# A modulated layer: sparse attention, recurrent branch and PEER feed-forward

A Trainium2 kernel in raw Bass, and a series of changes to it. Each change is traced through the code, then its result is given.

The kernel runs one layer over 256 tokens, with every engine programmed by hand and ordered by semaphores. The sync engine streams projection weights through `ring` in pieces of four row blocks. The Pool engine loads the modulation weights through the four slots of `aring`, where DVE sums most pieces into `partial` and PE multiplies the pieces of `ADA_PE`. PE works through the list `JOBS`, each job using one of four PSUM bank pairs (`JOB_AT[name] % NPAIR`): `psum_full` counts finished jobs, `psum_freed` counts the copies made by ACT and by DVE, and `start_job` waits until the job four places back has been copied out. Buffers such as `sm`, `small` and `uT` serve several phases in turn, so each new tenant relies on a wait that covers the readers of the last one.

## The inputs

The reference program's inputs, by name, type and shape:

~~~text
x: float32 [1, 256, 2048]
c: float32 [1, 2048]
positions: int32 [1, 256]
w_ada: float32 [1, 2048, 12288]
b_ada: float32 [1, 12288]
w_in: float32 [1, 2048, 6224]
conv_w: float32 [1, 4, 1024]
conv_b: float32 [1, 1024]
w_rg_a: float32 [1, 8, 128, 128]
b_rg_a: float32 [1, 1024]
w_rg_x: float32 [1, 8, 128, 128]
b_rg_x: float32 [1, 1024]
lru_lambda: float32 [1, 1024]
k_idx_g: float32 [1, 64]
w_out: float32 [1, 2048, 2048]
ln1_g: float32 [1, 2048]
ln1_b: float32 [1, 2048]
w_pq: float32 [1, 2048, 2048]
peer_sub_keys: float32 [1, 8, 2, 128, 128]
peer_u: float32 [1, 16384, 2048]
peer_v: float32 [1, 16384, 2048]
ln2_g: float32 [1, 2048]
ln2_b: float32 [1, 2048]
~~~

## The kernel

This version passes the check below. Parts that the changes do not touch are left out, as marked.

~~~python
from contextlib import ExitStack
import numpy as np
import concourse.bass as bass
from concourse import mybir
ALU = mybir.AluOpType
ACT = mybir.ActivationFunctionType
AX = mybir.AxisListType
F32 = mybir.dt.float32
I32 = mybir.dt.int32
U32 = mybir.dt.uint32
P = 128
SEQ = 256
TB = SEQ // P
D = 2048
KT = D // P
D_LRU = 1024
NLT = D_LRU // P
CONV_W = 4
NH, HD = 8, 128
NI, ID = 16, 64
CHUNK = 64
TOPK = 64
D_IN = 2 * D_LRU + 3 * NH * HD + NI * ID + ID + NI
COL_Q, COL_QI, COL_KI = 2 * D_LRU, 2 * D_LRU + 3 * NH * HD, 2 * D_LRU + 3 * NH * HD + NI * ID
NT = D_IN - COL_Q
T_Q, T_K, T_V, T_QI, T_KI, T_WI = 0, 1024, 2048, 3072, 4096, 4160
PH, NK, PK = 8, 128, 16
EPS = 1e-5
ALPHA = 2.0 ** 0.25
ROPE_THETA = 500000.0
RA, RI = 16, 8
NF = RA + RI
NEG = -1.0e30
TAKEN = -3.0e38
PIECE_K = 4
NPIECE = KT // PIECE_K
CW = 512
RING = 3
ARING = 4
NGR = 8
FIRST_SLOT = RING
NPAIR = 4
DVE_ROWS = (2, 5, 8, 11)
PE_ROWS = tuple(k for k in range(PK) if k not in DVE_ROWS)
NPE = len(PE_ROWS)
NDIAG = 8
LO, HI = 0, 1
SH1, SC1, GT1, SH2, SC2, GT2 = range(6)
CHUNKS = [(w, c) for w, n in (("qi", 2), ("xl", 2), ("gl", 2), ("q", 2), ("k", 2), ("v", 2), ("wo", 4), ("pq", 4))
          for c in range(n)]
ADA = [(g, half) for g in (SH1, SC1, GT1, SC2, SH2, GT2) for half in range(2)]
ADA_PE = (1, 3)
PAIR_PIECES = 2 * NPIECE
_dve = [(i, n) for i in range(len(ADA)) if i not in ADA_PE for n in range(PAIR_PIECES)]
_pe = [(i, n) for i in ADA_PE for n in range(PAIR_PIECES)]
ADA_PIECES = [piece for both in zip(_dve, _pe) for piece in both] + _dve[len(_pe):]
ADA_POS = {piece: n for n, piece in enumerate(ADA_PIECES)}
_pairs = [i for i in range(len(ADA)) if i not in ADA_PE]
ADA_SLOT = {i: n % 2 for n, i in enumerate(_pairs)}
ADA_BEFORE = {i: _pairs[n - 2] for n, i in enumerate(_pairs) if n >= 2}
JOBS = [("par", 0, "dve"), ("row", 0, "act"), ("row", 1, "act")] + [("zt", i, "act") for i in range(4)]
JOBS += [("ada", 0, "dve"), ("ada", 1, "dve"), ("row", 2, "act"), ("row", 3, "act"), ("par", 1, "dve")]
JOBS += [("ada", 2, "dve"), ("ada", 3, "dve")]
JOBS += [("qi", 0, "act"), ("kiwi", 0, "act"), ("qi", 1, "act"), ("ada", 4, "dve"), ("xl", 0, "act")]
JOBS += [("kit", 0, "act"), ("qit", 0, "act"), ("qit", 1, "act"), ("ada", 5, "dve"), ("xl", 1, "act"), ("ada", 6, "dve")]
JOBS += [("lg", i, "act") for i in range(6)]
JOBS += [("gl", 0, "act"), ("gl", 1, "act")] + [("gate", i, "act") for i in range(4)]
JOBS += [("ada", 7, "dve"), ("q", 0, "act"), ("ada", 8, "dve"), ("q", 1, "act"), ("ada", 9, "dve"), ("k", 0, "act"), ("ada", 10, "dve")]
JOBS += [("k", 1, "act"), ("v", 0, "act"), ("ada", 11, "dve")]
JOBS += [("qt", 0, "act"), ("qt", 1, "act"), ("kt", 0, "act"), ("kt", 1, "act")]
# ... lines 71 to 80 left out
JOB_AT = {(kind, i): n for n, (kind, i, _) in enumerate(JOBS)}
JOB_ENG = [e for _, _, e in JOBS]
BC_SEEN = [i for k, i, _ in JOBS if k == "bc"]
PAR_C, PAR_BADA = 0, KT
PAR_CW, PAR_CB, PAR_BA, PAR_BX, PAR_LAM = 112, 144, 152, 160, 168
NPAR = 176
UNITS = [(0, 0, 8, P), (1, 0, 4, SEQ), (1, 4, 4, SEQ)]
LG_UNITS = [(0, 0, 8, P), (0, 8, 8, P)] + [(1, 4 * i, 4, SEQ) for i in range(4)]
class Steps:
    def __init__(self, eng, sem):
        self.eng, self.sem, self.n = eng, sem, 0
    def mark(self, ins):
        ins.then_inc(self.sem, 1)
        self.n += 1
    def settle(self):
        self.eng.wait_ge(self.sem, self.n)
    def restart(self):
        self.settle()
        self.eng.sem_clear(self.sem)
        self.n = 0
    def seq(self, ins):
        self.mark(ins)
        self.settle()
def lg_col(j, n, keys):
    return ((j % 2) * (n // 2) + j // 2) * keys
def take(eng, sem):
    eng.wait_ge(sem, 1)
    eng.sem_clear(sem)
def build_layer(nc, x, c, positions, w_ada, b_ada, w_in, conv_w, conv_b, w_rg_a, b_rg_a, w_rg_x, b_rg_x,
                lru_lambda, k_idx_g, w_out, ln1_g, ln1_b, w_pq, peer_sub_keys, peer_u, peer_v, ln2_g, ln2_b, out):
    ctx = ExitStack()
    with ctx:
        def sb(name, shape, dt=F32):
            return ctx.enter_context(nc.sbuf_tensor(name, shape, dt))
        def sem(name):
            return ctx.enter_context(nc.semaphore(name))
# ... lines 117 to 135 left out
        PT = work[2].rearrange("p (u n) -> p u n", u=2)
# ... lines 137 to 151 left out
        cand = small[:, 0:256].rearrange("p (a c) -> p a c", a=PK)
        onehot = small[:, 256:512].rearrange("p (a c) -> p a c", a=PK)
        stage = small[:, 512:768].rearrange("p (a n) -> p a n", a=2)
        ident = sb("ident", [P, P])
        ones = sb("ones", [P, P])
        diag = sm[:, :, 512:1024].rearrange("p u (k n) -> p u k n", k=4)
        vec_diag = [uT[:, 8 * i:8 * i + 8, :].rearrange("p (h u n) t -> p h u (n t)", h=2, u=2)
                    .rearrange("p h u (k m) -> p h u k m", k=4) for i in range(2)]
        zeros = sm[:, 0, 0:512]
        ada_row = [v[0:1, :].rearrange("p (c n) -> p c n", c=2) for v in (sm[:, 0, :], small)]
        late = [w.rearrange("p (k n) -> p k n", k=PIECE_K) for w in work[2:5]]
        paramA, paramB = sm[:, 0, 0:P], sm[:, 1, 0:P]
        parT = sb("parT", [P, NPAR])
        sT = sb("sT", [P, KT])
        mod = sb("mod", [P, 6 * KT])
        pos_i = sb("pos_i", [P, TB], I32)
# ... lines 168 to 202 left out
        ps = ctx.enter_context(nc.psum_tensor("ps", [P, NPAIR, 1024], F32))
        def scores_of(u):
            return sm[:, u, :] if u < 2 else work[1][:, 0:1024]
# ... lines 206 to 266 left out
        SRC = {"qi": (w_in, COL_QI), "q": (w_in, COL_Q), "k": (w_in, COL_Q + 1024), "v": (w_in, COL_Q + 2048),
# ... lines 268 to 270 left out
        LATE = (len(CHUNKS) - 4) * NPIECE + RING
        def piece_place(n):
            if n < LATE:
                return ring[:, n % RING], piece_landed[n % RING], n // RING + 1
            n -= LATE
            return late[n % RING], late_landed[n % RING], n // RING + 1
        def await_piece_used(eng, n):
            if n % NPIECE == NPIECE - 1:
                await_job(eng, CHUNKS[n // NPIECE])
            else:
                eng.wait_ge(pieces_used, n - n // NPIECE + 1)
        def await_ada_used(eng, n):
            on_pe = [i in ADA_PE for i, _ in ADA_PIECES[0:n + 1]]
            used = on_pe.count(on_pe[n])
            if on_pe[n] and used % NPIECE == 0:
                await_job(eng, ("row", used // NPIECE - 1))
            elif on_pe[n]:
                eng.wait_ge(ada_multiplied, used - used // NPIECE)
            else:
                eng.wait_ge(ada_summed, used)
        def slot_of(k):
            return (k + FIRST_SLOT) % NGR
        def diag_of(vec, i):
            return diag if vec == GT2 else vec_diag[(GT1, SC2, SH2).index(vec) % 2][:, i]
        def bank(name):
            return ps[:, JOB_AT[name] % NPAIR, :]
        def await_job(eng, name):
            eng.wait_ge(psum_full, JOB_AT[name] + 1)
        def await_taken(eng, name):
            n = JOB_AT[name]
            eng.wait_ge(psum_freed[JOB_ENG[n]], JOB_ENG[0:n + 1].count(JOB_ENG[n]))
        block = ctx.enter_context(nc.Block())
        @block.sync
        def _(sp_):
            for b in range(TB):
                sp_.dma_start(xres[:, b, :], x[0, b * P:(b + 1) * P, :]).then_inc(x_landed[b], 16)
            await_ada_used(sp_, 2 * 2 * PAIR_PIECES - ARING)
            n = 0
            for kind, col in CHUNKS:
                w, c0 = SRC[kind]
                for q in range(NPIECE):
                    if n == LATE:
                        sp_.wait_ge(z2_ready, TB)
                    elif LATE < n < LATE + RING:
                        sp_.wait_ge(u2_ready, TB)
                    elif n >= RING:
                        await_piece_used(sp_, n - RING)
                    place, landed, _ = piece_place(n)
                    src = w[0, q * PIECE_K * P:(q + 1) * PIECE_K * P, c0 + col * CW:c0 + (col + 1) * CW]
                    sp_.dma_start(place, src.rearrange("(k p) n -> p k n", p=P)).then_inc(landed, 16)
                    n += 1
            for b in range(TB):
                sp_.wait_ge(out_ready, b + 1)
                sp_.dma_start(out[0, b * P:(b + 1) * P, :], xres[:, b, :]).then_inc(out_landed, 16)
            sp_.wait_ge(out_landed, 16 * TB)
        @block.gpsimd
        def _(pool):
            g = nc.gpsimd
            def load_ada(n):
                if n >= ARING:
                    await_ada_used(pool, n - ARING)
                i, m = ADA_PIECES[n]
                (grp, half), cc, q = ADA[i], m // NPIECE, m % NPIECE
                c0 = grp * D + (2 * half + cc) * CW
                src = w_ada[0, q * PIECE_K * P:(q + 1) * PIECE_K * P, c0:c0 + CW]
                g.dma_start(aring[:, n % ARING], src.rearrange("(k p) n -> p k n", p=P)).then_inc(
                    ada_landed[n % ARING], 16)
            for n in range(ARING):
# ... lines 339 to 347 left out
                g.memset(freq[:, RA + j:RA + j + 1], f).then_inc(consts_ready, 1)
            steps.settle()
            g.affine_select(out=ident[:, :], in_=ident[:, :], compare_op=ALU.not_equal, fill=1.0, base=0,
                            pattern=[[-1, P]], channel_multiplier=1).then_inc(consts_ready, 1)
            g.iota(iota_i[:, :], pattern=[[1, PK]], base=0, channel_multiplier=0).then_inc(consts_ready, 1)
            for n in range(ARING, len(ADA_PIECES)):
                if n == 2 * 2 * PAIR_PIECES:
                    pool.wait_ge(zt_scaled, 1)
                load_ada(n)
            def diagonals(vec):
                for i in range(2):
                    if vec == SH2:
                        await_job(pool, ("bc", (GT1, 1)))
                    elif vec == GT2 and i == 1:
                        await_job(pool, ("bc", (GT2, 0)))
                    j = vec * KT + 8 * i
                    cols = mod[:, j:j + 8].rearrange("p (u k) -> p u k", u=2).unsqueeze(3)
                    eye = ident[:, :].unsqueeze(1).unsqueeze(1)
                    g.tensor_tensor(diag_of(vec, i), eye.to_broadcast([P, 2, 4, P]), cols.to_broadcast([P, 2, 4, P]),
                                    ALU.mult).then_inc(diag_built, 1)
            await_taken(pool, ("ada", len(ADA) - 1))
            await_job(pool, ("v", 1))
            for vec in (GT1, SC2, SH2, GT2):
                diagonals(vec)
            for slot in slot_free:
                pool.sem_inc(slot, 1)
            def gather_head(par, pace=False):
                take(pool, idx_ready)
                for use in range(4):
                    for i in range(NGR):
                        k, s = (use % 2) * NGR + i, slot_of(i)
                        if pace and use == 0 and s < RING:
                            await_piece_used(pool, LATE - 1)
                        if pace and use < 2:
                            n = LATE - 3 + k * (len(CHUNKS) * NPIECE - LATE + 3) // (PK + 4)
                            if n >= LATE:
                                await_piece_used(pool, n)
                        take(pool, slot_free[s])
                        rows = u_rows if use < 2 else v_rows
# ... lines 387 to 397 left out
        def _(act):
            s = nc.scalar
            steps = Steps(act, act_step)
            def free(ins):
                ins.then_inc(psum_freed["act"], 1)
            def row(v, n):
                return v.rearrange("l (r p) -> (l r) p", p=P)[0:n]
            act.dma_start(paramA[PAR_C:PAR_C + KT, :], c.rearrange("l (r p) -> (l r) p", p=P)).then_inc(c_landed, 16)
            act.dma_start(paramA[PAR_BADA:PAR_BADA + 96, :], row(b_ada, 96)).then_inc(c_landed, 16)
            act.dma_start(paramB[0:32, :], conv_w[0].rearrange("j (n p) -> (j n) p", p=P)).then_inc(params_landed, 16)
            for i, v in enumerate((conv_b, b_rg_a, b_rg_x, lru_lambda)):
                act.dma_start(paramB[32 + 8 * i:40 + 8 * i, :], row(v, 8)).then_inc(params_landed, 16)
            for b in range(TB):
                act.dma_start(pos_i[:, b:b + 1], positions[0, b * P:(b + 1) * P].unsqueeze(1)).then_inc(small_landed, 16)
            act.dma_start(kig[:, :], k_idx_g[0].partition_broadcast(P)).then_inc(small_landed, 16)
            await_taken(act, ("par", 0))
            s.activation(sT[:, :], parT[:, PAR_C:PAR_C + KT], ACT.Silu).then_inc(sT_ready, 1)
            for b in range(TB):
                act.wait_ge(var_ready, b + 1)
                s.activation(rstd[:, b:b + 1], rstd[:, b:b + 1], ACT.Sqrt).then_inc(std_ready, 1)
            def keep_row(i):
                await_job(act, ("row", i))
                free(s.copy(ada_row[i // 2][:, i % 2, :], bank(("row", i))[0:1, 0:CW]))
            keep_row(0)
            keep_row(1)
            for i in range(4):
                b, half = i // 2, i % 2
                await_job(act, ("zt", i))
                free(s.copy(uT[:, 8 * half:8 * half + 8, b * P:(b + 1) * P],
                            bank(("zt", i)).rearrange("p (k t) -> p k t", k=8)))
            keep_row(2)
            keep_row(3)
            act.dma_start(w_tail, w_in[0, :, COL_KI:D_IN].rearrange("(k p) n -> p k n", p=P)).then_inc(tail_landed, 16)
            act.dma_start(gate_w[:, 0], w_rg_a[0].rearrange("n d e -> d n e")).then_inc(gates_landed, 16)
            act.dma_start(gate_w[:, 1], w_rg_x[0].rearrange("n d e -> d n e")).then_inc(gates_landed, 16)
            act.wait_ge(ang_ready, 1)
            s.activation(sin[:, :, :], ang[:, :, :], ACT.Sin).then_inc(sincos_ready, 1)
            s.activation(cos[:, :, :], ang2[:, :, :], ACT.Sin).then_inc(sincos_ready, 1)
            act.wait_ge(lam_exp, 1)
            s.activation(sp[:, 1, :], sp[:, 0, :], ACT.Exp).then_inc(lam_exp, 1)
            def keep(kind, cc, at):
                await_job(act, (kind, cc))
                free(s.copy(tok[:, :, at + cc * CW:at + (cc + 1) * CW],
                            bank((kind, cc)).rearrange("p (b n) -> p b n", b=TB)))
            keep("qi", 0, T_QI)
            await_job(act, ("kiwi", 0))
            free(s.copy(tok[:, :, T_KI:NT],
                        bank(("kiwi", 0)).rearrange("p (b n) -> p b n", b=TB)[:, :, 0:80]))
            for b in range(TB):
                act.wait_ge(var_ready, TB + b + 1)
                s.activation(rstd[:, b:b + 1], rstd[:, b:b + 1], ACT.Sqrt).then_inc(std_ready, 1)
            keep("qi", 1, T_QI)
            def keep_xl(i):
                await_job(act, ("xl", i))
                free(s.copy(xlp[:, 4 * i:4 * i + 4, 3:3 + SEQ], bank(("xl", i)).rearrange("p (n t) -> p n t", n=4)))
            def keep_gl(i):
                await_job(act, ("gl", i))
                free(s.activation(concatT[:, 4 * i:4 * i + 4, :], bank(("gl", i)).rearrange("p (n t) -> p n t", n=4),
                                  ACT.Gelu_apprx_tanh))
# ... lines 457 to 484 left out
            s.activation(th[:, :, :], th[:, :, :], ACT.Sqrt).then_inc(sqrt_ready, 1)
            def broadcast_out(vec, slot):
                for i in range(2):
                    await_job(act, ("bc", (vec, i)))
                    free(s.copy(bc[slot][:, 1024 * i:1024 * (i + 1)], bank(("bc", (vec, i)))))
            keep("q", 0, T_Q)
# ... lines 491 to 501 left out
            def exps(u):
                b, h0, n, keys = UNITS[u]
                act.wait_ge(scored_ready, u + 1)
                for h in range(n):
                    sl = scores_of(u)[:, h * keys:(h + 1) * keys]
                    s.activation(sl, sl, ACT.Exp, bias=amax[:, 8 * u + h:8 * u + h + 1],
                                 accum_out=asum[:, 8 * u + h:8 * u + h + 1]).then_inc(exp_ready, 1)
            def keep_p(u):
                await_job(act, ("pt", u))
                free(s.copy(PT[:, u % 2, :], bank(("pt", u))))
            def keep_y(u):
                b, h0, n, keys = UNITS[u]
                await_job(act, ("pv", u))
                free(s.copy(concatT[:, NLT + h0:NLT + h0 + n, b * P:(b + 1) * P],
                            bank(("pv", u))[:, 0:n * P].rearrange("p (h t) -> p h t", h=n)))
# ... lines 517 to 525 left out
            def broadcast_out(vec, slot):
                for i in range(2):
                    await_job(act, ("bc", (vec, i)))
                    free(s.copy(bc[slot][:, 1024 * i:1024 * (i + 1)], bank(("bc", (vec, i)))))
# ... lines 530 to 536 left out
            def deviation(b, i):
                act.wait_ge(var_ready, 2 * TB + 2 * b + i + 1)
                s.activation(rstd[:, b:b + 1], rstd[:, b:b + 1], ACT.Sqrt).then_inc(std_ready, 1)
            def modulated(i):
                b, half = i // 2, i % 2
                await_job(act, ("ut", i))
                for j in range(8):
                    k = 8 * half + j
                    ins = s.activation(uT[:, k, b * P:(b + 1) * P], bank(("ut", i))[:, j * P:(j + 1) * P], ACT.Identity,
                                       bias=mod[:, SH2 * KT + k:SH2 * KT + k + 1],
                                       scale=mod[:, SC2 * KT + k:SC2 * KT + k + 1])
                    if j < 7:
                        steps.mark(ins)
                free(ins)
# ... lines 551 to 563 left out
            def keep_queries(name, first, n):
                await_job(act, ("pq", name))
                free(s.copy(qpT[:, first:first + n, :],
                            bank(("pq", name))[:, 0:n * SEQ].rearrange("p (h t) -> p h t", h=n)))
                await_job(act, ("sc", name))
                free(s.copy(keyscore[:, :].rearrange("p (b n) -> p b n", b=TB)[:, :, P * first:P * (first + n)],
                            bank(("sc", name)).rearrange("p (b n) -> p b n", b=TB)[:, :, 0:n * P]))
# ... lines 571 to 575 left out
            for i in range(1, 4):
                keep_queries(i, 4 * i, 4)
            act.dma_start(bc[BC_G], ln2_g[0].partition_broadcast(P)).then_inc(ln2_landed, 16)
            act.dma_start(bc[BC_B], ln2_b[0].partition_broadcast(P)).then_inc(ln2_landed, 16)
            await_taken(act, ("sc", 3))
            act.wait_ge(peer_zeros, 1)
            s.copy(vsum[0].rearrange("p (a n) -> p a n", a=4), zeros.unsqueeze(1).to_broadcast([P, 4, 512])).then_inc(
                vsum_zeroed, 1)
            for b in range(TB):
                with act.Fori(0, PH // 2) as r:
                    for par in range(2):
                        it = r * 2 + (PH * b + par)
                        act.wait_ge(top_ready, it + 1)
                        s.activation(gexp[:, par, :], tops[:, par, :], ACT.Exp, bias=ntop[:, par:par + 1],
                                     accum_out=gsum[:, par:par + 1]).then_inc(gexp_ready, 1)
                        s.copy(flat, tokbuf[:, bass.ds(it * 256 + 256, 256)]).then_inc(stage_ready, 1)
                        act.wait_ge(dots_done, it + 1)
                        s.activation(gel[:, par, :], dots[:, par, :], ACT.Gelu_apprx_tanh).then_inc(gel_ready, 1)
                        act.wait_ge(hk_ready, it + 1)
                        for j, k in enumerate(PE_ROWS):
                            act.wait_ge(v_started, it * NPE + (j + 2))
                            n = (par * NPE + j) % NDIAG
                            s.mul(diag[:, n // 4, n % 4, :], ident[:, :], hk[:, par, k:k + 1]).then_inc(diag_ready, 1)
                act.wait_ge(var_ready, 4 * TB + b + 1)
                s.activation(rstd[:, b:b + 1], rstd[:, b:b + 1], ACT.Sqrt).then_inc(std_ready, 1)
        @block.vector
        def _(dve):
            v = nc.vector
            steps = Steps(dve, dve_step)
            norms = [0]
            def free(ins):
                ins.then_inc(psum_freed["dve"], 1)
            def normalise(b, dst, src, stats=None, gain=None, offset=None):
                w = src.shape[-1]
                parts = max(1, w // 512)
                if stats is None:
                    stats = st
                    for i in range(parts):
                        steps.mark(v.bn_stats(st[:, i, :], src[:, i * (w // parts):(i + 1) * (w // parts)]))
                    steps.settle()
                steps.seq(v.bn_aggr(mv[:, b, :], stats[:, 0:parts, :]))
                v.tensor_scalar(rstd[:, b:b + 1], mv[:, b, 1:2], EPS, None, ALU.add).then_inc(var_ready, 1)
                norms[0] += 1
                dve.wait_ge(std_ready, norms[0])
                steps.seq(v.reciprocal(rstd[:, b:b + 1], rstd[:, b:b + 1]))
                if gain is not None:
                    steps.seq(v.scalar_tensor_tensor(out=dst, in0=src, scalar=mv[:, b, 0:1], in1=gain,
                                                     op0=ALU.subtract, op1=ALU.mult))
                    return v.scalar_tensor_tensor(out=dst, in0=dst, scalar=rstd[:, b:b + 1], in1=offset,
                                                  op0=ALU.mult, op1=ALU.add)
                return v.tensor_scalar(dst, src, mv[:, b, 0:1], rstd[:, b:b + 1], ALU.subtract, ALU.mult)
            def channel_params(i, c0, n):
                await_job(dve, ("par", i))
                free(v.tensor_copy(parT[:, c0:c0 + n], bank(("par", i))[:, 0:n]))
            def ada_sums(i, chunks=(0, 1)):
                dve.wait_ge(sT_ready, 1)
                if i in ADA_BEFORE and 0 in chunks:
                    await_job(dve, ("ada", ADA_BEFORE[i]))
                for cc in chunks:
                    acc = partial[:, ADA_SLOT[i], cc, :]
                    for k in range(KT):
                        n = ADA_POS[i, cc * NPIECE + k // PIECE_K]
                        w = aring[:, n % ARING, k % PIECE_K, :]
                        if k % PIECE_K == 0:
                            dve.wait_ge(ada_landed[n % ARING], 16 * (n // ARING + 1))
                        if k == 0:
                            ins = v.tensor_scalar(acc, w, sT[:, k:k + 1], None, ALU.mult)
                        else:
                            ins = v.scalar_tensor_tensor(out=acc, in0=w, scalar=sT[:, k:k + 1], in1=acc,
                                                         op0=ALU.mult, op1=ALU.add)
                        if k % PIECE_K == PIECE_K - 1:
                            ins.then_inc(ada_summed, 1)
                            await_ada_used(dve, n)
                        else:
                            steps.seq(ins)
            def ada_out(i):
                group, half = ADA[i]
                j = group * KT + 8 * half
                await_job(dve, ("ada", i))
                free(v.scalar_tensor_tensor(out=mod[:, j:j + 8], in0=bank(("ada", i))[:, 0:8],
                                            scalar=0.0 if group in (SH1, SH2) else 1.0,
                                            in1=parT[:, PAR_BADA + j:PAR_BADA + j + 8], op0=ALU.add, op1=ALU.add))
                await_taken(dve, ("ada", i))
            channel_params(0, 0, 112)
            for b in range(TB):
                ada_sums(0, (b,))
                dve.wait_ge(x_landed[b], 16)
                normalise(b, z[:, b, :], xres[:, b, :]).then_inc(z_ready, 1)
            ada_sums(2)
            await_taken(dve, ("par", 0))
            ada_out(0)
            ada_out(1)
# ... lines 668 to 671 left out
            for k in range(KT):
                v.tensor_scalar(uT[:, k, :], uT[:, k, :], mod[:, SC1 * KT + k:SC1 * KT + k + 1],
                                mod[:, SH1 * KT + k:SH1 * KT + k + 1], ALU.mult, ALU.add).then_inc(zt_scaled, 1)
            await_taken(dve, ("par", 1))
            TWO_PI = 2.0 * np.pi
# ... lines 677 to 679 left out
            ROUND = 1.5 * 2.0 ** 23
# ... lines 681 to 706 left out
            NTERM = 9
# ... lines 708 to 718 left out
            def rope(col, heads, width, half, f0):
                xs = tok[:, :, col:col + heads * width].rearrange("p b (h w) -> p b h w", h=heads)
                x1, x2 = xs[:, :, :, 0:half], xs[:, :, :, half:2 * half]
                cs = cos[:, :, f0:f0 + half].unsqueeze(2).to_broadcast([P, TB, heads, half])
                sn = sin[:, :, f0:f0 + half].unsqueeze(2).to_broadcast([P, TB, heads, half])
                n = TB * heads * half
                t = [ropet[:, i * 512:i * 512 + n].rearrange("p (b h f) -> p b h f", b=TB, h=heads) for i in range(4)]
                steps.mark(v.tensor_tensor(t[0], x1, cs, ALU.mult))
                steps.mark(v.tensor_tensor(t[1], x2, sn, ALU.mult))
                steps.mark(v.tensor_tensor(t[2], x2, cs, ALU.mult))
                steps.mark(v.tensor_tensor(t[3], x1, sn, ALU.mult))
                steps.settle()
                steps.mark(v.tensor_tensor(x1, t[0], t[1], ALU.subtract))
                return v.tensor_tensor(x2, t[2], t[3], ALU.add)
            ada_sums(4)
            dve.wait_ge(sincos_ready, 2)
            await_taken(dve, ("kiwi", 0))
            for b in range(TB):
                ki = tok[:, b, T_KI:T_KI + ID]
                steps.seq(normalise(b, ki, ki))
                steps.seq(v.tensor_tensor(ki, ki, kig[:, :], ALU.mult))
            steps.seq(rope(T_KI, 1, ID, RI, RA))
            for i in range(2):
                v.tensor_copy(kd[:, :, ID * i:ID * (i + 1)], tok[:, :, T_KI:T_KI + ID]).then_inc(kd_ready, 1)
            steps.seq(v.tensor_scalar(tok[:, :, T_WI:T_WI + NI], tok[:, :, T_WI:T_WI + NI], NI ** -0.5, None, ALU.mult))
            ada_sums(5)
            await_taken(dve, ("qi", 1))
            rope(T_QI, NI, ID, RI, RA).then_inc(qi_roped, 1)
            ada_out(4)
            ada_sums(6)
            def conv(i):
                await_taken(dve, ("xl", i))
                for j in range(CONV_W):
                    for n in range(4 * i, 4 * i + 4):
                        wj = parT[:, PAR_CW + j * NLT + n:PAR_CW + j * NLT + n + 1]
                        if j == 0:
                            ins = v.tensor_scalar(xc[:, n], xlp[:, n, 0:SEQ], wj, parT[:, PAR_CB + n:PAR_CB + n + 1],
                                                  ALU.mult, ALU.add)
                        else:
                            ins = v.scalar_tensor_tensor(out=xc[:, n], in0=xlp[:, n, j:j + SEQ], scalar=wj,
                                                         in1=xc[:, n], op0=ALU.mult, op1=ALU.add)
                        if j < CONV_W - 1:
                            steps.mark(ins)
                        else:
                            ins.then_inc(xc_ready, 1)
                    if j < CONV_W - 1:
                        steps.settle()
            conv(0)
            ada_out(5)
            ada_out(6)
            seen = 0
            for i, (b, h0, n, keys) in enumerate(LG_UNITS):
                await_taken(dve, ("lg", i))
                for j in range(n):
                    h = h0 + j
                    wcol = tok[:, b, T_WI + h:T_WI + h + 1]
                    o = lg_col(j, n, keys)
# ... lines 776 to 791 left out
                    keys = (b + 1) * P
                    steps.seq(v.max(m8[:, :], score[:, b, 0:keys]))
                    steps.seq(v.match_replace(score[:, b, 0:keys], m8[:, :], score[:, b, 0:keys], TAKEN))
            for b in range(TB):
                keys = (b + 1) * P
                steps.seq(v.tensor_scalar(score[:, b, 0:keys], score[:, b, 0:keys], TAKEN / 2, NEG, ALU.is_gt, ALU.mult))
            conv(1)
            ada_sums(7)
            ada_sums(8)
            dve.wait_ge(xc_ready, NLT)
            await_taken(dve, ("gate", 3))
            steps.seq(v.tensor_tensor(xc[:, :, :], xc[:, :, :], ig[:, :, :], ALU.mult))
            dve.wait_ge(decay_ready, NLT)
# ... lines 805 to 835 left out
            def probabilities(u):
                b, h0, n, keys = UNITS[u]
                dve.wait_ge(exp_ready, sum(w[2] for w in UNITS[0:u + 1]))
                tot = asum[:, 8 * u:8 * u + n]
                steps.seq(v.reciprocal(tot, tot))
                sc = scores_of(u).rearrange("p (h k) -> p h k", h=n)
                v.tensor_tensor(sc, sc, tot.unsqueeze(2).to_broadcast([P, n, keys]), ALU.mult).then_inc(prob_ready, 1)
            for u in range(len(UNITS)):
                attention_scores(u)
            for u in range(len(UNITS)):
                probabilities(u)
            def residual(cc):
                await_job(dve, ("wo", cc))
                sl = slice(cc * CW, (cc + 1) * CW)
                pb = bank(("wo", cc)).rearrange("p (b n) -> p b n", b=TB)
                tmp = sm[:, :, 0:CW]
                free(v.tensor_tensor(tmp, pb, bc[BC_GT1][:, sl].unsqueeze(1).to_broadcast([P, TB, CW]), ALU.mult))
                await_taken(dve, ("wo", cc))
                steps.seq(v.scalar_tensor_tensor(out=xres[:, :, sl], in0=xres[:, :, sl], scalar=ALPHA, in1=tmp,
                                                 op0=ALU.mult, op1=ALU.add))
                for b in range(TB):
                    steps.mark(v.bn_stats(st2[:, b, cc, :], xres[:, b, sl]))
# ... lines 858 to 960 left out
        def _(pe):
            t = nc.tensor
            piece = [0]
            def ada_total(i):
                out_ = start_job(("ada", i))
                await_ada_used(pe, ADA_POS[i, PAIR_PIECES - 1])
                for j in range(8):
                    last = t.matmul(out_[:, j:j + 1], partial[:, ADA_SLOT[i], j // 4, j % 4 * P:(j % 4 + 1) * P],
                                    ones[:, 0:1], start=True, stop=True)
                last.then_inc(psum_full, 1)
            def start_job(name):
                n = JOB_AT[name]
                if n >= NPAIR:
                    await_taken(pe, (JOBS[n - NPAIR][0], JOBS[n - NPAIR][1]))
                return bank(name)
            def stream(name, step):
                out_ = start_job(name)
                for q in range(NPIECE):
                    n = piece[0]
                    place, landed, count = piece_place(n)
                    pe.wait_ge(landed, 16 * count)
                    for kk in range(PIECE_K):
                        last = step(out_, q * PIECE_K + kk, place[:, kk, :])
                    last.then_inc(psum_full if q == NPIECE - 1 else pieces_used, 1)
                    piece[0] += 1
            def token_step(act_T, fresh=False):
                def step(out_, k, w):
                    if fresh:
                        pe.wait_ge(zt_scaled, k + 1)
                    for b in range(TB):
                        last = t.matmul(out_[:, b * CW:(b + 1) * CW], act_T[:, k, b * P:(b + 1) * P], w,
                                        start=(k == 0), stop=(k == KT - 1))
                    return last
                return step
            def channel_step(out_, k, w):
                for j in range(4):
                    last = t.matmul(out_[:, j * SEQ:(j + 1) * SEQ], w[:, j * P:(j + 1) * P], uT[:, k, :],
                                    start=(k == 0 and j % 2 == 0), stop=(k == KT - 1), skip_group_check=True)
                return last
            def transposes(name, tiles, rows=P):
                out_ = start_job(name)
                for j, tile_ in enumerate(tiles):
                    n = tile_.shape[0]
                    last = t.transpose(out_[:, j * P:j * P + n], tile_, ident[0:n, 0:n])
                last.then_inc(psum_full, 1)
            def token_transposes(name, col, i):
                transposes(name, [tok[:, b, col + (4 * i + j) * P:col + (4 * i + j + 1) * P]
                                  for j in range(4) for b in range(TB)])
# ... lines 1009 to 1011 left out
            def ada_row_of(i):
                out_ = start_job(("row", i))
                for q in range(NPIECE):
                    n = ADA_POS[ADA_PE[i // 2], i % 2 * NPIECE + q]
                    pe.wait_ge(ada_landed[n % ARING], 16 * (n // ARING + 1))
                    for kk in range(PIECE_K):
                        k = q * PIECE_K + kk
                        last = t.matmul(out_[0:1, 0:CW], sT[:, k:k + 1], aring[:, n % ARING, kk, :],
                                        start=(k == 0), stop=(k == KT - 1))
                    last.then_inc(ada_multiplied if q < NPIECE - 1 else psum_full, 1)
            def turn_rows(u):
                out_ = start_job(("ada", ADA_PE[u]))
                await_taken(pe, ("row", 2 * u + 1))
                for j in range(8):
                    last = t.matmul(out_[:, j:j + 1], ada_row[u][:, j // 4, j % 4 * P:(j % 4 + 1) * P],
                                    ones[0:1, 0:1], start=True, stop=True)
                last.then_inc(psum_full, 1)
            pe.wait_ge(sT_ready, 1)
            ada_row_of(0)
            ada_row_of(1)
            for i in range(4):
# ... lines 1033 to 1037 left out
            ada_row_of(2)
            ada_row_of(3)
            pe.wait_ge(params_landed, 16 * 5)
            transposes(("par", 1), [paramB[0:64, :]])
            ada_total(2)
            turn_rows(1)
            stream(("qi", 0), token_step(uT, fresh=True))
            pe.wait_ge(tail_landed, 16)
            out_ = start_job(("kiwi", 0))
            for k in range(KT):
                for b in range(TB):
                    last = t.matmul(out_[:, b * CW:b * CW + 80], uT[:, k, b * P:(b + 1) * P], w_tail[:, k, :],
                                    start=(k == 0), stop=(k == KT - 1))
            last.then_inc(psum_full, 1)
            stream(("qi", 1), token_step(uT))
            ada_total(4)
            stream(("xl", 0), channel_step)
            pe.wait_ge(kd_ready, 2)
            transposes(("kit", 0), [kd[:, b, :] for b in range(TB)])
            pe.wait_ge(qi_roped, 1)
            token_transposes(("qit", 0), T_QI, 0)
# ... lines 1059 to 1107 left out
            def turn(u):
                if u == 2:
                    await_job(pe, ("pv", 0))
                pe.wait_ge(prob_ready, u + 1)
                transposes(("pt", u), [scores_of(u)[:, j * P:(j + 1) * P] for j in range(8)])
            def attend(u):
                b, h0, n, keys = UNITS[u]
                out_ = start_job(("pv", u))
                await_taken(pe, ("pt", u))
                await_taken(pe, ("v", 1))
                for j in range(n):
                    for i in range(keys // P):
                        last = t.matmul(out_[:, j * P:(j + 1) * P],
                                        tok[:, i, T_V + (h0 + j) * HD:T_V + (h0 + j + 1) * HD],
                                        PT[:, u % 2, j * keys + i * P:j * keys + (i + 1) * P],
                                        start=(i == 0), stop=(i == keys // P - 1))
                last.then_inc(psum_full, 1)
# ... lines 1125 to 1130 left out
            def broadcast(vec):
                for i in range(2):
                    out_ = start_job(("bc", (vec, i)))
                    pe.wait_ge(diag_built, BC_SEEN.index((vec, i)) + 1)
                    for u in range(2):
                        last = t.matmul(out_[:, u * 512:(u + 1) * 512], ones[:, :],
                                        diag_of(vec, i)[:, u].rearrange("p k n -> p (k n)"), start=True, stop=True)
                    last.then_inc(psum_full, 1)
            broadcast(GT1)
            pe.wait_ge(lru_done, 1)
            await_taken(pe, ("pv", 2))
            stream(("wo", 0), token_step(concatT))
            broadcast(SC2)
# ... lines 1144 to 1147 left out
            def turn_z2(b):
                pe.wait_ge(z2_ready, b + 1)
                for half in range(2):
                    transposes(("ut", 2 * b + half),
                               [u2[:, b, (8 * half + k) * P:(8 * half + k + 1) * P] for k in range(8)])
            turn_z2(0)
            pe.wait_ge(subkeys_landed, 16)
            for i in range(2):
                transposes(("skt", i), [keyscore[:, (8 * i + j) * P:(8 * i + j + 1) * P] for j in range(8)])
            broadcast(GT2)
            turn_z2(1)
            def half_chunk(name, tiles, last_use):
                out_ = start_job(name)
                n0 = CHUNKS.index(("pq", 0)) * NPIECE
                for q in range(NPIECE):
                    place, landed, count = piece_place(n0 + q)
                    pe.wait_ge(landed, 16 * count)
                    await_taken(pe, ("ut", 2 + q * PIECE_K // 8))
                    for kk in range(PIECE_K):
                        k = q * PIECE_K + kk
                        for m, j in enumerate(tiles):
                            last = t.matmul(out_[:, m * SEQ:(m + 1) * SEQ], place[:, kk, j * P:(j + 1) * P], uT[:, k, :],
                                            start=(k == 0 and m == 0), stop=(k == KT - 1), skip_group_check=True)
                    if q == NPIECE - 1:
                        last.then_inc(psum_full, 1)
                    elif last_use:
                        last.then_inc(pieces_used, 1)
                    if last_use:
                        piece[0] += 1
            def sub_key_scores(name, first, n):
                out_ = start_job(("sc", name))
                await_taken(pe, ("pq", name))
                for b in range(TB):
                    for j in range(n):
                        hp = first + j
                        last = t.matmul(out_[:, (4 * b + j) * P:(4 * b + j + 1) * P], qpT[:, hp, b * P:(b + 1) * P],
                                        subkT[:, hp, :], start=True, stop=True)
                last.then_inc(psum_full, 1)
# ... lines 1186 to 1194 left out
            for b in range(TB):
# ... lines 1196 to 1216 left out
                t.matmul(y[:, 0:512], ones[:, :], zeros, start=False, stop=True,
                         skip_group_check=True).then_inc(y_ready, 1)
_INS = ["x", "c", "positions", "w_ada", "b_ada", "w_in", "conv_w", "conv_b", "w_rg_a", "b_rg_a", "w_rg_x", "b_rg_x",
        "lru_lambda", "k_idx_g", "w_out", "ln1_g", "ln1_b", "w_pq", "peer_sub_keys", "peer_u", "peer_v", "ln2_g",
        "ln2_b"]
def kernel(**inputs):
# ... lines 1223 to 1226 left out
    for name in _INS:
        a = np.ascontiguousarray(inputs[name])
        arrays[f"in_{name}_dram"] = a
        args.append(nc.dram_tensor(f"in_{name}_dram", a.shape, mybir.dt.from_np(a.dtype), kind="ExternalInput").ap())
    args.append(nc.dram_tensor("out_dram", (1, SEQ, D), F32, kind="ExternalOutput").ap())
# ... lines 1232 to 1235 left out
~~~

## The check

Each version is built for the chip and then run in the instruction-level simulator with its race detector on. The run must end, and the outputs must be finite and agree with the reference within bounds. A version can fail by a data race (a PSUM bank conflict among them), a semaphore race, a deadlock, NaN or inf, wrong values, a read of memory that it has not written, or a refusal by the build. The simulator fills memory that was never written with NaN and refuses most reads of bytes that still belong to an earlier tile.

## Change 1, to the kernel above

~~~diff
--- before.py
+++ after.py
@@ -425,8 +425,7 @@
                 await_job(act, ("zt", i))
                 free(s.copy(uT[:, 8 * half:8 * half + 8, b * P:(b + 1) * P],
                             bank(("zt", i)).rearrange("p (k t) -> p k t", k=8)))
-            keep_row(2)
-            keep_row(3)
+            keep_row(1)
             act.dma_start(w_tail, w_in[0, :, COL_KI:D_IN].rearrange("(k p) n -> p k n", p=P)).then_inc(tail_landed, 16)
             act.dma_start(gate_w[:, 0], w_rg_a[0].rearrange("n d e -> d n e")).then_inc(gates_landed, 16)
             act.dma_start(gate_w[:, 1], w_rg_x[0].rearrange("n d e -> d n e")).then_inc(gates_landed, 16)
@@ -435,14 +434,13 @@
             s.activation(cos[:, :, :], ang2[:, :, :], ACT.Sin).then_inc(sincos_ready, 1)
             act.wait_ge(lam_exp, 1)
             s.activation(sp[:, 1, :], sp[:, 0, :], ACT.Exp).then_inc(lam_exp, 1)
+            await_job(act, ("kiwi", 0))
+            free(s.copy(tok[:, :, T_KI:NT],
+                        bank(("kiwi", 0)).rearrange("p (b n) -> p b n", b=TB)[:, :, 0:80]))
             def keep(kind, cc, at):
                 await_job(act, (kind, cc))
                 free(s.copy(tok[:, :, at + cc * CW:at + (cc + 1) * CW],
                             bank((kind, cc)).rearrange("p (b n) -> p b n", b=TB)))
-            keep("qi", 0, T_QI)
-            await_job(act, ("kiwi", 0))
-            free(s.copy(tok[:, :, T_KI:NT],
-                        bank(("kiwi", 0)).rearrange("p (b n) -> p b n", b=TB)[:, :, 0:80]))
             for b in range(TB):
                 act.wait_ge(var_ready, TB + b + 1)
                 s.activation(rstd[:, b:b + 1], rstd[:, b:b + 1], ACT.Sqrt).then_inc(std_ready, 1)
~~~

The change replaces `keep_row(2)` and `keep_row(3)` with a second `keep_row(1)`, moves the `kiwi` copy ahead of the definition of `keep`, and removes `keep("qi", 0, T_QI)`. Two things are to be checked: whether `psum_freed["act"]` still reaches every count that `await_taken` asks for, and whether `ada_row[1]` and the first 512 columns from `T_QI` in `tok` are written before they are read.

ACT frees `row` 0, `row` 1 and four `zt` jobs, six in all. The second `keep_row(1)` then gives increment 7 and the `kiwi` copy increment 8. `turn_rows(1)`, job 13, runs `await_taken(pe, ("row", 3))`, which asks for 8, while the `kiwi` copy waits for `psum_full` 16. PE would wait for ACT and ACT for PE, a closed circle.

`keep_row(2)`, `keep_row(3)` and `keep("qi", 0, T_QI)` wrote `ada_row[1]` and the first 512 columns from `T_QI`. Without them, `turn_rows(1)` and `rope(T_QI, NI, ID, RI, RA)` have no data there.

An earlier fault lies in the repeat itself. It writes `ada_row[0][:, 1, :]`, partition 0 of `sm[:, 0, 512:1024]`, after ACT has seen `psum_full` 7 from `zt` 3. `turn_rows(0)`, job 8, reads those bytes for `j` 4 to 7. Its waits ask ACT for increment 4 (`zt` 1, through `start_job`) and 2 (`row` 1), never 7. Nothing orders the write against the read. Job 8 precedes job 13, so this data race is met before the circle.

Verdict: it fails with a data race.

Result: the version failed with a data race.

~~~text
RaceCondition: Single-core race (core 0)
READ(sm) without proper synchronization with prior op WRITE(sm) which is Activation instruction #20, but this READ is only synchronized with Activation instructions through #17.
Prior Instruction I-1492 : ACT TensorCopy wait:S[psum_full]>=3 out=[dt.float32@sm_set+512:[[2048, 1], [1, 512]]] in=[dt.float32@ps_set+2048:[[4096, 1], [1, 512]]]  update:S[psum_freed_by_act]++1
Current Instruction I-4017 :  PE Matmult out=[dt.float32@ps_set+4:[[4096, 128], [1, 1]]] in=[dt.float32@ones_set:[[128, 1], [1, 1]], dt.float32@sm_set+512:[[2048, 1], [1, 128]]] start_tensor_calc=True stop_tensor_calc=True tile_size=(32, 128) tile_position=(0, 0) 
~~~

## Change 2, to the kernel above

~~~diff
--- before.py
+++ after.py
@@ -1049,6 +1049,7 @@
                     last = t.matmul(out_[:, b * CW:b * CW + 80], uT[:, k, b * P:(b + 1) * P], w_tail[:, k, :],
                                     start=(k == 0), stop=(k == KT - 1))
             last.then_inc(psum_full, 1)
+            stream(("qi", 0), token_step(uT))
             stream(("qi", 1), token_step(uT))
             ada_total(4)
             stream(("xl", 0), channel_step)
@@ -1134,7 +1135,7 @@
                     pe.wait_ge(diag_built, BC_SEEN.index((vec, i)) + 1)
                     for u in range(2):
                         last = t.matmul(out_[:, u * 512:(u + 1) * 512], ones[:, :],
-                                        diag_of(vec, i)[:, u].rearrange("p k n -> p (k n)"), start=True, stop=True)
+                                        diag[:, u].rearrange("p k n -> p (k n)"), start=True, stop=True)
                     last.then_inc(psum_full, 1)
             broadcast(GT1)
             pe.wait_ge(lru_done, 1)
@@ -1156,13 +1157,13 @@
                 transposes(("skt", i), [keyscore[:, (8 * i + j) * P:(8 * i + j + 1) * P] for j in range(8)])
             broadcast(GT2)
             turn_z2(1)
+            await_taken(pe, ("ut", 3))
             def half_chunk(name, tiles, last_use):
                 out_ = start_job(name)
                 n0 = CHUNKS.index(("pq", 0)) * NPIECE
                 for q in range(NPIECE):
                     place, landed, count = piece_place(n0 + q)
                     pe.wait_ge(landed, 16 * count)
-                    await_taken(pe, ("ut", 2 + q * PIECE_K // 8))
                     for kk in range(PIECE_K):
                         k = q * PIECE_K + kk
                         for m, j in enumerate(tiles):
~~~

The change adds a second `stream(("qi", 0), token_step(uT))` after the `kiwi` matmuls, makes `broadcast` read `diag`, and replaces the waits inside `half_chunk` with one `await_taken(pe, ("ut", 3))`. Two things are to be checked: whether the `diag` that `broadcast` reads holds what `diagonals` built, and whether `piece[0]` and `psum_full` still agree with `CHUNKS` and `JOBS`.

`diag_of` sends GT1, SC2 and SH2 to `vec_diag`, inside `uT`; only GT2 gives `diag`, which is `sm[:, :, 512:1024]`. `broadcast(GT1)` would therefore multiply what the attention scores left in `sm`, not the diagonal that `diag_built` announced. That fault comes late in PE's queue. The single wait for `ut` 3 covers both waits it replaces.

`JOBS` and `CHUNKS` each list `qi` 0 once. The second stream consumes pieces 4 to 7, which hold `qi` 1, and raises `psum_full` once too often.

Its first matmul already breaks. `start_job(("qi", 0))` is job 14, bank pair 2, and asks for `row` 3, ACT's free 8. `start_job` for `kiwi`, job 15, asked only for a DVE free. `keep("qi", 0, T_QI)` reads pair 2 after `psum_full` 15 and gives free 9, which PE has not awaited. Piece 4 loads once `pieces_used` is 2, a count of PE's own. PE thus writes a bank that ACT may still be reading. The Trainium skill's page "PSUM — Partial Sum Buffer" states that the hardware does not arbitrate such a pair.

Verdict: it fails with a data race.

Result: the version failed with a data race.

~~~text
PsumBankConflict: PSUM bank conflict (core 0): PE WRITE(ps) and the earlier Activation READ(ps) both use PSUM bank 4, partitions 0-31, and nothing orders them: the earlier instruction is Activation instruction #28 and engine PE is only synchronized with Activation instructions through #21. Two engines may not access one 2048-byte PSUM bank within the same 32-partition quadrant at the same time, reads included and whether or not their bytes overlap (here partitions 0-127 on Activation and 0-127 on PE): the bank is one single-ported RAM per partition and the hardware does not arbitrate. On trn2 the NEFF runs to completion and NRT reports TRAINIUM_NC_ERROR_TYPE_PSUM_COLLISION (NRT_EXEC_COMPLETED_WITH_ERR, code 1004), a colliding read can return corrupted data and a colliding Activation or DVE write is mostly dropped; measured for every pairing of a PE write, an Activation read or write and a DVE read or write in one block, clean across quadrants and across banks. Order the two with a semaphore wait, or put them on different banks. (neuron-cc's scheduler fences such pairs, in a pass concourse does not run; Tile serializes the accesses to each PSUM bank.)
[cut]
~~~

## Change 3, to the kernel above

This one passes the check and is taken as given; a later change starts from it.

~~~diff
--- before.py
+++ after.py
@@ -155,8 +155,6 @@
         ident = sb("ident", [P, P])
         ones = sb("ones", [P, P])
         diag = sm[:, :, 512:1024].rearrange("p u (k n) -> p u k n", k=4)
-        vec_diag = [uT[:, 8 * i:8 * i + 8, :].rearrange("p (h u n) t -> p h u (n t)", h=2, u=2)
-                    .rearrange("p h u (k m) -> p h u k m", k=4) for i in range(2)]
         zeros = sm[:, 0, 0:512]
         ada_row = [v[0:1, :].rearrange("p (c n) -> p c n", c=2) for v in (sm[:, 0, :], small)]
         late = [w.rearrange("p (k n) -> p k n", k=PIECE_K) for w in work[2:5]]
@@ -290,8 +288,6 @@
                 eng.wait_ge(ada_summed, used)
         def slot_of(k):
             return (k + FIRST_SLOT) % NGR
-        def diag_of(vec, i):
-            return diag if vec == GT2 else vec_diag[(GT1, SC2, SH2).index(vec) % 2][:, i]
         def bank(name):
             return ps[:, JOB_AT[name] % NPAIR, :]
         def await_job(eng, name):
@@ -304,7 +300,7 @@
         def _(sp_):
             for b in range(TB):
                 sp_.dma_start(xres[:, b, :], x[0, b * P:(b + 1) * P, :]).then_inc(x_landed[b], 16)
-            await_ada_used(sp_, 2 * 2 * PAIR_PIECES - ARING)
+            await_ada_used(sp_, 2 * 2 * PAIR_PIECES - ARING - 1)
             n = 0
             for kind, col in CHUNKS:
                 w, c0 = SRC[kind]
@@ -356,17 +352,16 @@
                 load_ada(n)
             def diagonals(vec):
                 for i in range(2):
-                    if vec == SH2:
-                        await_job(pool, ("bc", (GT1, 1)))
-                    elif vec == GT2 and i == 1:
-                        await_job(pool, ("bc", (GT2, 0)))
+                    n = BC_SEEN.index((vec, i))
+                    if n:
+                        await_job(pool, ("bc", BC_SEEN[n - 1]))
                     j = vec * KT + 8 * i
                     cols = mod[:, j:j + 8].rearrange("p (u k) -> p u k", u=2).unsqueeze(3)
                     eye = ident[:, :].unsqueeze(1).unsqueeze(1)
-                    g.tensor_tensor(diag_of(vec, i), eye.to_broadcast([P, 2, 4, P]), cols.to_broadcast([P, 2, 4, P]),
+                    g.tensor_tensor(diag, eye.to_broadcast([P, 2, 4, P]), cols.to_broadcast([P, 2, 4, P]),
                                     ALU.mult).then_inc(diag_built, 1)
             await_taken(pool, ("ada", len(ADA) - 1))
-            await_job(pool, ("v", 1))
+            await_job(pool, ("pt", 1))
             for vec in (GT1, SC2, SH2, GT2):
                 diagonals(vec)
             for slot in slot_free:
@@ -730,7 +725,6 @@
                 steps.settle()
                 steps.mark(v.tensor_tensor(x1, t[0], t[1], ALU.subtract))
                 return v.tensor_tensor(x2, t[2], t[3], ALU.add)
-            ada_sums(4)
             dve.wait_ge(sincos_ready, 2)
             await_taken(dve, ("kiwi", 0))
             for b in range(TB):
@@ -741,6 +735,7 @@
             for i in range(2):
                 v.tensor_copy(kd[:, :, ID * i:ID * (i + 1)], tok[:, :, T_KI:T_KI + ID]).then_inc(kd_ready, 1)
             steps.seq(v.tensor_scalar(tok[:, :, T_WI:T_WI + NI], tok[:, :, T_WI:T_WI + NI], NI ** -0.5, None, ALU.mult))
+            ada_sums(4)
             ada_sums(5)
             await_taken(dve, ("qi", 1))
             rope(T_QI, NI, ID, RI, RA).then_inc(qi_roped, 1)
@@ -766,6 +761,7 @@
             conv(0)
             ada_out(5)
             ada_out(6)
+            conv(1)
             seen = 0
             for i, (b, h0, n, keys) in enumerate(LG_UNITS):
                 await_taken(dve, ("lg", i))
@@ -795,7 +791,6 @@
             for b in range(TB):
                 keys = (b + 1) * P
                 steps.seq(v.tensor_scalar(score[:, b, 0:keys], score[:, b, 0:keys], TAKEN / 2, NEG, ALU.is_gt, ALU.mult))
-            conv(1)
             ada_sums(7)
             ada_sums(8)
             dve.wait_ge(xc_ready, NLT)
@@ -1134,7 +1129,7 @@
                     pe.wait_ge(diag_built, BC_SEEN.index((vec, i)) + 1)
                     for u in range(2):
                         last = t.matmul(out_[:, u * 512:(u + 1) * 512], ones[:, :],
-                                        diag_of(vec, i)[:, u].rearrange("p k n -> p (k n)"), start=True, stop=True)
+                                        diag[:, u].rearrange("p k n -> p (k n)"), start=True, stop=True)
                     last.then_inc(psum_full, 1)
             broadcast(GT1)
             pe.wait_ge(lru_done, 1)
@@ -1156,13 +1151,13 @@
                 transposes(("skt", i), [keyscore[:, (8 * i + j) * P:(8 * i + j + 1) * P] for j in range(8)])
             broadcast(GT2)
             turn_z2(1)
+            await_taken(pe, ("ut", 3))
             def half_chunk(name, tiles, last_use):
                 out_ = start_job(name)
                 n0 = CHUNKS.index(("pq", 0)) * NPIECE
                 for q in range(NPIECE):
                     place, landed, count = piece_place(n0 + q)
                     pe.wait_ge(landed, 16 * count)
-                    await_taken(pe, ("ut", 2 + q * PIECE_K // 8))
                     for kk in range(PIECE_K):
                         k = q * PIECE_K + kk
                         for m, j in enumerate(tiles):
~~~

## Change 4, on top of change 3

~~~diff
--- before.py
+++ after.py
@@ -61,7 +61,7 @@
 JOBS = [("par", 0, "dve"), ("row", 0, "act"), ("row", 1, "act")] + [("zt", i, "act") for i in range(4)]
 JOBS += [("ada", 0, "dve"), ("ada", 1, "dve"), ("row", 2, "act"), ("row", 3, "act"), ("par", 1, "dve")]
 JOBS += [("ada", 2, "dve"), ("ada", 3, "dve")]
-JOBS += [("qi", 0, "act"), ("kiwi", 0, "act"), ("qi", 1, "act"), ("ada", 4, "dve"), ("xl", 0, "act")]
+JOBS += [("kiwi", 0, "act"), ("qi", 0, "act"), ("qi", 1, "act"), ("ada", 4, "dve"), ("xl", 0, "act")]
 JOBS += [("kit", 0, "act"), ("qit", 0, "act"), ("qit", 1, "act"), ("ada", 5, "dve"), ("xl", 1, "act"), ("ada", 6, "dve")]
 JOBS += [("lg", i, "act") for i in range(6)]
 JOBS += [("gl", 0, "act"), ("gl", 1, "act")] + [("gate", i, "act") for i in range(4)]
@@ -300,7 +300,7 @@
         def _(sp_):
             for b in range(TB):
                 sp_.dma_start(xres[:, b, :], x[0, b * P:(b + 1) * P, :]).then_inc(x_landed[b], 16)
-            await_ada_used(sp_, 2 * 2 * PAIR_PIECES - ARING - 1)
+            await_job(sp_, ("row", 3))
             n = 0
             for kind, col in CHUNKS:
                 w, c0 = SRC[kind]
@@ -347,8 +347,6 @@
                             pattern=[[-1, P]], channel_multiplier=1).then_inc(consts_ready, 1)
             g.iota(iota_i[:, :], pattern=[[1, PK]], base=0, channel_multiplier=0).then_inc(consts_ready, 1)
             for n in range(ARING, len(ADA_PIECES)):
-                if n == 2 * 2 * PAIR_PIECES:
-                    pool.wait_ge(zt_scaled, 1)
                 load_ada(n)
             def diagonals(vec):
                 for i in range(2):
@@ -430,17 +428,17 @@
             s.activation(cos[:, :, :], ang2[:, :, :], ACT.Sin).then_inc(sincos_ready, 1)
             act.wait_ge(lam_exp, 1)
             s.activation(sp[:, 1, :], sp[:, 0, :], ACT.Exp).then_inc(lam_exp, 1)
+            await_job(act, ("kiwi", 0))
+            free(s.copy(tok[:, :, T_KI:NT],
+                        bank(("kiwi", 0)).rearrange("p (b n) -> p b n", b=TB)[:, :, 0:80]))
             def keep(kind, cc, at):
                 await_job(act, (kind, cc))
                 free(s.copy(tok[:, :, at + cc * CW:at + (cc + 1) * CW],
                             bank((kind, cc)).rearrange("p (b n) -> p b n", b=TB)))
-            keep("qi", 0, T_QI)
-            await_job(act, ("kiwi", 0))
-            free(s.copy(tok[:, :, T_KI:NT],
-                        bank(("kiwi", 0)).rearrange("p (b n) -> p b n", b=TB)[:, :, 0:80]))
             for b in range(TB):
                 act.wait_ge(var_ready, TB + b + 1)
                 s.activation(rstd[:, b:b + 1], rstd[:, b:b + 1], ACT.Sqrt).then_inc(std_ready, 1)
+            keep("qi", 0, T_QI)
             keep("qi", 1, T_QI)
             def keep_xl(i):
                 await_job(act, ("xl", i))
@@ -652,8 +650,8 @@
                                             in1=parT[:, PAR_BADA + j:PAR_BADA + j + 8], op0=ALU.add, op1=ALU.add))
                 await_taken(dve, ("ada", i))
             channel_params(0, 0, 112)
-            for b in range(TB):
-                ada_sums(0, (b,))
+            ada_sums(0)
+            for b in range(TB):
                 dve.wait_ge(x_landed[b], 16)
                 normalise(b, z[:, b, :], xres[:, b, :]).then_inc(z_ready, 1)
             ada_sums(2)
@@ -978,10 +976,8 @@
                         last = step(out_, q * PIECE_K + kk, place[:, kk, :])
                     last.then_inc(psum_full if q == NPIECE - 1 else pieces_used, 1)
                     piece[0] += 1
-            def token_step(act_T, fresh=False):
+            def token_step(act_T):
                 def step(out_, k, w):
-                    if fresh:
-                        pe.wait_ge(zt_scaled, k + 1)
                     for b in range(TB):
                         last = t.matmul(out_[:, b * CW:(b + 1) * CW], act_T[:, k, b * P:(b + 1) * P], w,
                                         start=(k == 0), stop=(k == KT - 1))
@@ -1036,14 +1032,15 @@
             transposes(("par", 1), [paramB[0:64, :]])
             ada_total(2)
             turn_rows(1)
-            stream(("qi", 0), token_step(uT, fresh=True))
             pe.wait_ge(tail_landed, 16)
             out_ = start_job(("kiwi", 0))
             for k in range(KT):
+                pe.wait_ge(zt_scaled, k + 1)
                 for b in range(TB):
                     last = t.matmul(out_[:, b * CW:b * CW + 80], uT[:, k, b * P:(b + 1) * P], w_tail[:, k, :],
                                     start=(k == 0), stop=(k == KT - 1))
             last.then_inc(psum_full, 1)
+            stream(("qi", 0), token_step(uT))
             stream(("qi", 1), token_step(uT))
             ada_total(4)
             stream(("xl", 0), channel_step)
~~~

The change puts `kiwi` before `qi` 0, moves the per-`k` `zt_scaled` waits to `kiwi`, runs `ada_sums(0)` whole before normalising, and alters the start waits for weight loads. Two things are to be checked: whether all engines produce and free `kiwi` and `qi` 0 in `JOBS` order without a circular wait, and whether `ring` and `aring` are filled only after earlier reads of their bytes.

PE issues `kiwi`, `qi` 0 and `qi` 1 as jobs 14, 15 and 16, and ACT frees them as its 9th, 10th and 11th, as `JOBS` counts. Between the `kiwi` copy and `keep("qi", 0, T_QI)`, ACT waits for `var_ready` 3 and 4. DVE raises these in `normalise(b, ki, ki)` after `await_taken(dve, ("kiwi", 0))`, which is free 9, already given. DVE asks for `qi` 1 only after that, so no circle closes. `kiwi` waits for `zt_scaled` 1 to 16, so `qi` 0, behind it on PE, reads a finished `uT`.

Piece 32 goes to `aring` slot 0, and `load_ada` still waits until piece 28 there is summed, `ada_summed` 15. For `ring`, the old start wait was `ada_multiplied` 11. The new one, `psum_full` 11, comes from the last matmul of `ada_row_of(3)`, after 12 such increments, so it implies the old. Later pieces keep `await_piece_used`. `ada_sums(0)` needs even pieces 0 to 14; the odd ones between are read by rows 0 and 1, jobs 1 and 2, which wait for no normalising.

Verdict: it passes the check.

Result: the version passed the check.

## Change 5, on top of change 4

~~~diff
--- before.py
+++ after.py
@@ -156,7 +156,7 @@
         ones = sb("ones", [P, P])
         diag = sm[:, :, 512:1024].rearrange("p u (k n) -> p u k n", k=4)
         zeros = sm[:, 0, 0:512]
-        ada_row = [v[0:1, :].rearrange("p (c n) -> p c n", c=2) for v in (sm[:, 0, :], small)]
+        ada_row = sm[0:1, :, :].rearrange("p u (c n) -> p (u c) n", c=2)
         late = [w.rearrange("p (k n) -> p k n", k=PIECE_K) for w in work[2:5]]
         paramA, paramB = sm[:, 0, 0:P], sm[:, 1, 0:P]
         parT = sb("parT", [P, NPAR])
@@ -410,7 +410,7 @@
                 s.activation(rstd[:, b:b + 1], rstd[:, b:b + 1], ACT.Sqrt).then_inc(std_ready, 1)
             def keep_row(i):
                 await_job(act, ("row", i))
-                free(s.copy(ada_row[i // 2][:, i % 2, :], bank(("row", i))[0:1, 0:CW]))
+                free(s.copy(ada_row[:, i, :], bank(("row", i))[0:1, 0:CW]))
             keep_row(0)
             keep_row(1)
             for i in range(4):
@@ -620,11 +620,11 @@
             def channel_params(i, c0, n):
                 await_job(dve, ("par", i))
                 free(v.tensor_copy(parT[:, c0:c0 + n], bank(("par", i))[:, 0:n]))
-            def ada_sums(i, chunks=(0, 1)):
+            def ada_sums(i):
                 dve.wait_ge(sT_ready, 1)
-                if i in ADA_BEFORE and 0 in chunks:
+                if i in ADA_BEFORE:
                     await_job(dve, ("ada", ADA_BEFORE[i]))
-                for cc in chunks:
+                for cc in range(2):
                     acc = partial[:, ADA_SLOT[i], cc, :]
                     for k in range(KT):
                         n = ADA_POS[i, cc * NPIECE + k // PIECE_K]
@@ -1014,7 +1014,7 @@
                 out_ = start_job(("ada", ADA_PE[u]))
                 await_taken(pe, ("row", 2 * u + 1))
                 for j in range(8):
-                    last = t.matmul(out_[:, j:j + 1], ada_row[u][:, j // 4, j % 4 * P:(j % 4 + 1) * P],
+                    last = t.matmul(out_[:, j:j + 1], ada_row[:, 2 * u + j // 4, j % 4 * P:(j % 4 + 1) * P],
                                     ones[0:1, 0:1], start=True, stop=True)
                 last.then_inc(psum_full, 1)
             pe.wait_ge(sT_ready, 1)
~~~

The change places all four rows of `ada_row` in partition 0 of `sm`, indexes them directly in `keep_row` and `turn_rows`, and drops the `chunks` argument of `ada_sums`. Two things are to be checked: whether `turn_rows` reads the same `ada_row` rows that `keep_row` wrote, and whether every other tenant of `sm`, `paramA` and `paramB` included, has been read before `keep_row` writes its bytes.

`keep_row(i)` writes `ada_row[:, i, :]`, and `turn_rows(u)` reads rows `2 * u + j // 4`: 0 and 1 for `u` 0, 2 and 3 for `u` 1. The indices agree. The version it starts from already runs `ada_sums(0)` whole, so `chunks` loses no use there.

Rows 0 and 1 lie in `sm[:, 0, :]` over `paramA`. `keep_row(0)` waits for `psum_full` 2, and `par` 0 is job 0, so `paramA` has been read. Row 2 now lies in `sm[0:1, 1, 0:512]`, and `paramB` is `sm[:, 1, 0:P]`: 128 columns of partition 0 coincide. The DMA from `conv_w` fills that partition and raises `params_landed`, which PE awaits only before `par` 1, job 11. ACT issued the DMA but waits for it nowhere before `keep_row(2)`, which waits only for `psum_full` 10, job 9.

By the Trainium skill's page "DMA: Bandwidth & Descriptors", only the completion semaphore shows that data has landed. The two writes are unordered: the row can replace convolution weights before `par` 1 reads them, or the DMA can overwrite the row.

Verdict: it fails with a data race.

Result: the version failed with a data race.

~~~text
RaceCondition: Single-core race (core 0)
WRITE(sm) without proper synchronization with prior op WRITE(sm) that updates params_landed to 16, but this WRITE only waited on params_landed >= 0. The prior op is SDMA packets on HWDGE queue of Activation (qActDynamicHW) engines 0,1,2,3,4,5,6,7,8,9,10,11,12,13,14,15 (#2 on engine 0).
Prior Instruction I-1468 : ACT DMACopy out=[dt.float32@sm_set+1024:[[2048, 32], [1, 128]]] in=[dt.float32@in_conv_w_dram_set:[[128, 32], [1, 128]]] queue=qActDynamicHW mode=Copy oob_is_err=True cce_op=AluOpType.bypass single_packet=False ant_dge_precooked=True  update:S[params_landed]+=16
Current Instruction I-1495 : ACT TensorCopy wait:S[psum_full]>=10 out=[dt.float32@sm_set+1024:[[2048, 1], [1, 512]]] in=[dt.float32@ps_set+1024:[[4096, 1], [1, 512]]]  update:S[psum_freed_by_act]++1
~~~
